# A change to a kernel

A Trainium2 kernel in Tile. Each change is traced through the code before it is run; then its result is given, and at the end why.

## The inputs

From the reference program:

~~~python
D_MODEL = 1024
BATCH = 1
SEQ = 1024
DEPTH = 1
DEC_BATCH = 8
DEC_SEQ = 4
PAST_LEN = 8192
PAGE_SIZE = 128
RET_HEADS = 4
RET_DK = D_MODEL // 8
RET_DV = 2 * RET_DK
RET_QK = RET_HEADS * RET_DK
RET_V = RET_HEADS * RET_DV
RET_CHUNK = 128
ROPE_BASE = 10000.0
SG_GROUPS = 4
SG_GW = D_MODEL // 8
SG_W = SG_GROUPS * SG_GW
SG_CHUNK = 128
X_HEADS = 4
X_DH = D_MODEL // 8
X_W = X_HEADS * X_DH
MEM_LEN = 256
N_BRANCH = 3
D_FF = 2816
CONV_W = 3
EPS = 1e-6
IN_WIDTHS = (RET_QK, RET_QK, RET_V, RET_V, SG_W, SG_W, X_W, N_BRANCH * D_MODEL)
IN_COLS = sum(IN_WIDTHS)
kernel_name = "retention_sgu_memxattn_convffn_step"
F32 = jnp.float32
_first_inputs = setup_inputs
_narrow_inputs = setup_inputs
~~~

The reference program's inputs, by name, type and shape:

~~~text
x_prompt: float32 [1, 1024, 1024]
x_sample: float32 [8, 4, 1024]
mem_prompt: float32 [1, 256, 1024]
state_ret: float32 [1, 8, 4, 128, 256]
state_conv: float32 [1, 8, 2, 5632]
cache_mem_k: float32 [1, 8, 256, 4, 128]
cache_mem_v: float32 [1, 8, 256, 4, 128]
norm_mix_g: float32 [1, 1024]
w_in: float32 [1, 1024, 7680]
b_gate: float32 [1, 3072]
ret_gn_g: float32 [1, 4, 256]
sg_ln_g: float32 [1, 512]
sg_ws: float32 [1, 4, 128, 128]
sg_bs: float32 [1, 4, 128]
mem_norm_g: float32 [1, 1024]
w_mem_kv: float32 [1, 1024, 1024]
w_br_ret: float32 [1, 1024, 1024]
w_br_sg: float32 [1, 512, 1024]
w_br_x: float32 [1, 512, 1024]
w_o: float32 [1, 1024, 1024]
norm_ffn_g: float32 [1, 1024]
w_up: float32 [1, 1024, 5632]
conv_w: float32 [1, 3, 5632]
conv_b: float32 [1, 5632]
w_down: float32 [1, 2816, 1024]
norm_final_g: float32 [1024]
~~~

## The kernel

This version passes the check below. Parts that the changes do not touch are left out, as marked.

~~~python
from collections import deque
from contextlib import ExitStack
import concourse.bass as bass
import concourse.tile as tile
from concourse import mybir
from concourse._compat import with_exitstack
F32 = mybir.dt.float32
F32R = mybir.dt.float32r
AF = mybir.ActivationFunctionType
ALU = mybir.AluOpType
AX = mybir.AxisListType
P = 128
D = 1024
TP = 1024
NSAMP = 32
T = TP + NSAMP
CH = ((0, 384), (384, 384), (768, 288))
H = 4
DK = 128
DV = 256
MEM = 256
NUP = 44
NFF = 22
EPS = 1e-6
NSLOT = 40
# ... lines 26 to 39 stand in the diff
    o += [("gc", 0), ("gc", 1)]
    o += [("bs", j) for j in range(4)]
    for m in range(8):
        if m < 6:
            o += [("gc", m + 2)]
        if m % 2 == 0:
            o += [("bx", m // 2)]
    o += [("ga", m) for m in range(8)]
    o += [("br", m) for m in range(8)]
    o += [("wo", m) for m in range(8)]
# ... lines 50 to 60 left out
SLABS = slab_order()
@with_exitstack
def step_kernel(ctx: ExitStack, tc: tile.TileContext, xT, memT, wslab, cst, ident_d, rope, vec, sgc, sgm, sgs,
                sret, kc, vc, hist, yT, sretp, cstate, ckT, cv, srets, sgv):
    nc = tc.nc
    cp = ctx.enter_context(tc.tile_pool(name="cp", bufs=1))
    wp = ctx.enter_context(tc.tile_pool(name="wp", bufs=1))
    sp = ctx.enter_context(tc.tile_pool(name="sp", bufs=1))
    app = ctx.enter_context(tc.tile_pool(name="app", bufs=2, space=bass.MemoryType.PSUM))
    pctx = ctx.enter_context(ExitStack())
    mpp = pctx.enter_context(tc.tile_pool(name="mpp", bufs=2, space=bass.MemoryType.PSUM))
    dp = ctx.enter_context(tc.tile_pool(name="dp", bufs=1, space=bass.MemoryType.DRAM))
    def slot(name, dt=F32, shape=None):
        return sp.tile(shape or [P, T], dt, tag="S", name=name, bufs=NSLOT)
    def small(name, shape, bufs=2):
        return cp.tile(shape, F32, tag=name, name=name, bufs=bufs)
    def mp():
        return mpp.tile([P, 3, 512], F32, tag="mp", name="mp")
    def ap():
        return app.tile([P, 512], F32, tag="ap", name="ap")
    def dma(out, in_):
        nc.sync.dma_start(out=out, in_=in_)
    def mm(out, l, r, start=True, stop=True):
        nc.tensor.matmul(out=out, lhsT=l, rhs=r, start=start, stop=stop)
    def act(out, in_, func=AF.Identity, scale=1.0, bias=0.0, **kw):
        nc.scalar.activation(out=out, in_=in_, func=func, scale=scale, bias=bias, **kw)
    def vtt(out, a, b, op):
        nc.vector.tensor_tensor(out=out, in0=a, in1=b, op=op)
    def ptt(out, a, b, op):
        nc.gpsimd.tensor_tensor(out=out, in0=a, in1=b, op=op)
    def stt(out, a, s, b, op0, op1):
        nc.vector.scalar_tensor_tensor(out=out, in0=a, scalar=s, in1=b, op0=op0, op1=op1)
    def f(t):
        return t.bitcast(F32)
# ... lines 95 to 98 left out
    raws, hil, wst = {}, {}, {"d": 0, "p": 0, "live": 0}
    def w_dma():
        i = wst["d"]
        if i < len(SLABS) and i - wst["p"] < 2:
            t = wp.tile([P, 1024], F32, tag="wr", name="wr", bufs=2)
            dma(t, wslab[i])
            raws[i] = t
            wst["d"] += 1
    def w_prep():
        i = wst["p"]
# ... lines 109 to 132 stand in the diff
    def step():
        while gens:
            try:
                next(gens[0])
                return True
            except StopIteration:
                gens.popleft()
        return False
    wait = []
    def later(n, fn):
        wait.append([n, fn])
    def hook(w=1.0):
        for e in wait:
            e[0] -= 1
        while wait and wait[0][0] <= 0:
            wait.pop(0)[1]()
        rate[1] += rate[0] * w
        while rate[1] >= 1.0:
            rate[1] -= 1.0
            step()
    def drain():
        while step():
            pass
    def fm(key, ops, kbase=0, free=True, corder=False):
        hi, lo = w_get(key)
        hv = hi.rearrange("p (k c) -> p k c", c=P)
        lv = lo.rearrange("p (k c) -> p k c", c=P)
        ps = mp()
        n = len(ops)
        if corder:
            w_ahead()
            for c, (c0, w) in enumerate(CH):
                for k in range(n):
                    rh, rl = ops[k]
                    for i, (a, r) in enumerate(((hv, rh), (hv, rl), (lv, rh))):
                        mm(ps[:, c, 0:w], a[:, kbase + k, :], r[:, c0:c0 + w],
                           start=(k == 0 and i == 0), stop=(k == n - 1 and i == 2))
                    hook(1.0 / 3)
        else:
            for k in range(n):
                rh, rl = ops[k]
                for i, (a, r) in enumerate(((hv, rh), (hv, rl), (lv, rh))):
                    for c, (c0, w) in enumerate(CH):
                        mm(ps[:, c, 0:w], a[:, kbase + k, :], r[:, c0:c0 + w],
                           start=(k == 0 and i == 0), stop=(k == n - 1 and i == 2))
                if k == 0 or k == 3:
                    w_ahead()
                hook()
        if free:
            w_free(key)
        return ps
    def tm(keys, ops, evac):
        ws = [w_get(k) for k in keys]
        wv = [(a.rearrange("p (k c) -> p k c", c=256), b.rearrange("p (k c) -> p k c", c=256)) for a, b in ws]
        for t in range(9):
            if t % 3 == 0:
                ps = mp()
            M = P if t < 8 else NSAMP
            o = ps[0:M, t % 3, 0:256]
            for k in range(8):
                wh, wl = wv[k // 4]
                ah, al = ops[k]
                sl = slice(t * P, t * P + M)
                mm(o, ah[:, sl], wh[:, k % 4, :], start=(k == 0), stop=False)
                mm(o, ah[:, sl], wl[:, k % 4, :], start=False, stop=False)
                mm(o, al[:, sl], wh[:, k % 4, :], start=False, stop=(k == 7))
                if k == 3 and t < 8:
                    hook()
            if t % 3 == 2:
                for j in range(3):
                    u = t - 2 + j
                    evac(u, ps[0:P if u < 8 else NSAMP, j, 0:256])
            if t == 1:
                w_ahead()
            if t < 8:
# ... lines 208 to 260 stand in the diff
            dma(xr[k], xT[k])
        cosT = slot("cosT")
        sinT = slot("sinT")
        cB = slot("cB")
        dma(ident, ident_d)
# ... lines 266 to 302 stand in the diff
            sw = slot("sw")
            out = slot(name)
            for (a, b) in ((0, 64), (64, 0)):
                for o, i in zip(seg(sw), psv(ps)):
                    nc.scalar.copy(out=o[a:a + 64], in_=i[b:b + 64])
            for o, i, c in zip(seg(out), psv(ps), seg(cosT)):
                vtt(o, i, c, ALU.mult)
            ptt(sw, sw, sinT, ALU.mult)
            vtt(out, out, sw, ALU.add)
            return out
        def silu_evac(ps):
            th = slot("th")
            out = slot("silu")
            scaled(out, ps)
            act(th, out, AF.Tanh, scale=0.5)
            stt(out, th, 1.0, out, ALU.add, ALU.mult)
# ... lines 319 to 327 stand in the diff
            s0 = [slot("s0", shape=[P, 4, DV]) for _ in range(2)]
            for i in range(2):
                dma(s0[i], sret[h, :, 4 * i:4 * i + 4, :])
            qs = qt[:, TP:T]
            ks = kt[:, TP:T]
# ... lines 333 to 338 stand in the diff
                nc.vector.bn_stats(out=bs[0:M], in_=src)
# ... lines 340 to 346 stand in the diff
                rt = slot("rt")
                rts[p] = rt
                for i in range(2):
                    sl = slice((2 * p + i) * P, (2 * p + i + 1) * P)
                    mm(a[:, i * P:(i + 1) * P], kt[:, sl], qt[:, sl])
                for i in range(2):
                    sl = slice((2 * p + i) * P, (2 * p + i + 1) * P)
                    nc.tensor.transpose(a[:, 256 + i * P:256 + (i + 1) * P], kt[:, sl], ident)
                vtt(rt[:, 0:256].rearrange("p (a b) -> p a b", a=2), a[:, 0:256].rearrange("p (a b) -> p a b", a=2),
                    cB[:, CDM + h * P:CDM + (h + 1) * P].unsqueeze(1).to_broadcast([P, 2, P]), ALU.mult)
                act(rt[:, 256:512], a[:, 256:512], scale=cB[:, CKD + h:CKD + h + 1])
            def B(n):
# ... lines 359 to 371 left out
                S[0] = new
                norm_rows(a[:, 256:512], rt[:, 512 + i * DV:512 + (i + 1) * DV], P, cB[:, CEQ + h:CEQ + h + 1])
            def C(p):
                rt = rts.pop(p)
                a = ap()
                for e in range(2):
                    for i in range(2):
                        nc.tensor.transpose(a[:, e * 256 + i * P:e * 256 + (i + 1) * P],
                                            rt[:, 512 + i * DV + e * P:512 + i * DV + (e + 1) * P], ident)
                for e in range(2):
                    stt(ot[e][:, p * 256:(p + 1) * 256], a[:, e * 256:(e + 1) * 256],
                        vecs[:, VGN + 2 * h + e:VGN + 2 * h + e + 1], silu[e][:, p * 256:(p + 1) * 256],
# ... lines 384 to 402 stand in the diff
                    norm_rows(sc[0][0:32, 0:256], st[0:32, 512:768], 32, cB[0:32, CES + h:CES + h + 1])
# ... lines 404 to 410 stand in the diff
                if i % 2:
                    later(2, lambda: dma(srets[h, :, 4 * (i // 2):4 * (i // 2) + 4, :], t))
            def SD():
                a = ap()
                for e in range(2):
                    nc.tensor.transpose(a[:, e * 32:e * 32 + 32], st[0:32, 512 + e * P:512 + (e + 1) * P],
                                        ident[0:32, 0:32])
                for e in range(2):
                    stt(ot[e][:, TP:T], a[:, e * 32:e * 32 + 32],
                        vecs[:, VGN + 2 * h + e:VGN + 2 * h + e + 1], silu[e][:, TP:T], ALU.mult, ALU.mult)
# ... lines 421 to 429 left out
        mops = []
        mss = []
        scr = [dp.tile([P, T], F32, name=f"scr{i}") for i in range(16)]
        scx = [dp.tile([P, T], F32, name=f"scx{i}") for i in range(8)]
        def memprep():
# ... lines 435 to 441 left out
            for i in range(2):
                hi = slot("mh", F32R, [P, 4, MEM])
                lo = slot("ml", F32R, [P, 4, MEM])
                for k in range(4):
                    g = vecs[:, VMN + 4 * i + k:VMN + 4 * i + k + 1]
                    act(hi[:, k, :], mraw[i][:, k, :], scale=g)
                    stt(lo[:, k, :], mraw[i][:, k, :], g, f(hi[:, k, :]), ALU.mult, ALU.subtract)
                    mops.append((hi[:, k, :], lo[:, k, :]))
                    yield
                sq = slot("msq", shape=[P, 4, MEM])
                ptt(sq, mraw[i], mraw[i], ALU.mult)
                yield
                vtt(sq[:, 0:2, :], sq[:, 0:2, :], sq[:, 2:4, :], ALU.add)
                o = s[:, i * MEM:(i + 1) * MEM]
                vtt(o, sq[:, 0, :], sq[:, 1, :], ALU.add)
                if i:
                    vtt(s[:, 0:MEM], s[:, 0:MEM], o, ALU.add)
# ... lines 459 to 543 stand in the diff
        sgS = slot("sgS")
        dma(sgC[:, 0:640], sgc[:, 0:640])
        dma(sgW[:, 0:1024], sgc[:, 640:1664])
        dma(sgS[:, 0:160], sgm)
        dma(sgS[0:32, 256:384], sgs)
        vt = lambda t: vg[t // 2][:, t % 2, :] if t < 8 else sgS[0:32, 512:1024]
        def sg_setup():
            vtt(sgW[:, 0:512].rearrange("p (a b) -> p a b", a=4), sgW[:, 0:512].rearrange("p (a b) -> p a b", a=4),
                sgS[:, 0:128].unsqueeze(1).to_broadcast([P, 4, P]), ALU.mult)
            vtt(sgS[0:32, 256:384].rearrange("p (a b) -> p a b", a=4),
                sgS[0:32, 256:384].rearrange("p (a b) -> p a b", a=4),
                sgS[0:32, 128:160].unsqueeze(1).to_broadcast([32, 4, 32]), ALU.mult)
# ... lines 556 to 558 left out
        def ln_row(t):
            M = P if t < 8 else 32
# ... lines 561 to 596 left out
        def kc_load(h):
            if h < H:
                kcl[h] = [slot("kc", shape=[P, 4, MEM]) for _ in range(2)]
                for i in range(2):
                    dma(kcl[h][i], kc[h, :, 4 * i:4 * i + 4, :])
        def vc_load(h):
            if h < H:
                vcl[h] = [slot("vc", shape=[P, 4, 2, P]) for _ in range(2)]
                for i in range(2):
                    dma(vcl[h][i], vc[h, :, 4 * i:4 * i + 4])
        def xattn(h):
            KT, VM = ktv
            q = xq[h]
            kcs = kcl.pop(h)
            vcs = vcl.pop(h)
            ox = slot("ox")
# ... lines 613 to 619 stand in the diff
                sm = small("xsm", [P, 2])
                rc = small("xrc", [P, 2])
                nc.vector.tensor_reduce(out=mx[0:M, 0:n], in_=src, axis=AX.X, op=ALU.max, negate=True)
                for i in range(n):
                    act(dst[:, i, :], src[:, i, :], AF.Exp, bias=mx[0:M, i:i + 1], accum_out=sm[0:M, i:i + 1])
                nc.vector.reciprocal(out=rc[0:M, 0:n], in_=sm[0:M, 0:n])
                for i in range(n):
                    nc.vector.tensor_scalar(out=dst[:, i, :], in0=dst[:, i, :], scalar1=rc[0:M, i:i + 1],
                                            scalar2=None, op0=ALU.mult)
# ... lines 629 to 686 left out
        def reload(idx, dst):
            raw = {}
# ... lines 689 to 697 left out
        scale = float(DK) ** -0.5
        def sv_unit(fh):
            def sv_evac(t, o):
                act(vt(t)[:, fh * 256:(fh + 1) * 256], o, AF.Gelu_apprx_tanh,
                    scale=rtok[0:P if t < 8 else NSAMP, t:t + 1])
# ... lines 703 to 711 left out
        rate[0] = 1.0
# ... lines 713 to 738 left out
        drain()
        rate[0] = 0.5
# ... lines 741 to 743 left out
        drain()
        rate[0] = 0.0
# ... lines 746 to 751 left out
        rate[0] = 1.0
        for m in range(8):
            if m < 6:
                thc.append(gate(("gc", m + 2), 2, m + 2))
            drain()
# ... lines 757 to 759 left out
        raw = {}
# ... lines 761 to 772 left out
        rate[0] = 1.0
# ... lines 774 to 787 left out
        drain()
        mops = []
# ... lines 790 to 802 left out
        ssq = slot("ssq")
        for m in range(8):
            ps = fm(("wo", m), mops)
            x2 = xres.pop(m)
            for o, i in zip(seg(x2), psv(ps)):
                stt(o, i, 0.5, o, ALU.mult, ALU.add)
            hh, hl = slot("hh", F32R), slot("hl", F32R)
            g = vecs[:, VNF + m:VNF + m + 1]
            act(hh, x2, scale=g)
            stt(hl, x2, g, f(hh), ALU.mult, ALU.subtract)
            h2.append((hh, hl))
            dma(scx[m], x2)
            if m == 0:
                ptt(ssq, x2, x2, ALU.mult)
            else:
                sq = slot("sq")
                ptt(sq, x2, x2, ALU.mult)
# ... lines 820 to 833 stand in the diff
        coll = slot("coll", shape=[P, NUP, 18])
        hsl = slot("hist")
        dma(hsl[:, 0:NUP * 16], hist)
        hv_ = hsl[:, 0:NUP * 16].rearrange("p (m b j) -> p m b j", b=8, j=2)
        x2t = []
        def conv(mt, ps):
            z = slot("z")
            zs = small("zs", [P, 8, 6], 2)
            nc.gpsimd.memset(z[:, 0:2], 0.0)
            nc.gpsimd.tensor_copy(zs[:, :, 0:2], hv_[:, mt])
            vtt(z[:, 2:770].rearrange("p (a b) -> p a b", a=2), ps[:, 0:2, 0:384],
                rst[:, 0:768].rearrange("p (a b) -> p a b", a=2), ALU.mult)
# ... lines 846 to 852 left out
            def steps():
                act(c[:, 0:TP], z[:, 2:1026], scale=w(2), bias=b)
                act(cs, zs[:, :, 2:6], scale=w(2), bias=b)
                nc.gpsimd.tensor_copy(coll[:, mt, 0:2], z[:, 1024:1026])
                nc.gpsimd.tensor_copy(coll[:, mt, 2:18].rearrange("p (b j) -> p b j", b=8), zs[:, :, 4:6])
                yield
                for j in (1, 0):
                    stt(c[:, 0:TP], z[:, j:j + TP], w(j), c[:, 0:TP], ALU.mult, ALU.add)
                    stt(cs, zs[:, :, j:j + 4], w(j), cs, ALU.mult, ALU.add)
                    yield
            return c, steps()
        acts = {}
        def gated_act(j, ca, ga, cb, gb):
# ... lines 866 to 872 stand in the diff
                ps = fm(("up", j), h2)
                if j == 0:
                    early["ps"] = ps
                    ps = fm(("up", NFF), h2)
                    drain()
                    ca, ga = early["a"]
                    cb, gb = conv(NFF, ps)
                    for _ in ga:
                        pass
                    act(ca, ca, AF.Gelu_apprx_tanh)
                    gens.append(gated_act(j, ca, ga, cb, gb))
                    continue
                ca, ga = conv(j, ps)
# ... lines 886 to 891 left out
                drain()
                gens.append(gated_act(j, ca, ga, cb, gb))
        def dn_get(g):
            ws = []
            for j in (2 * g, 2 * g + 1):
                hi, lo = w_get(("dn", j))
                ws.append((hi.rearrange("p (k c) -> p k c", c=P), lo.rearrange("p (k c) -> p k c", c=P)))
            return ws
        def terms(g, ws):
            r = []
            for x in range(2):
                ah, al = acts[2 * g + x]
                r += [(ws[x][0], ah), (ws[x][0], al), (ws[x][1], ah)]
            return r
        def dn_free(g):
            for j in (2 * g, 2 * g + 1):
                w_free(("dn", j))
                del acts[j]
        def down(g):
            ws = dn_get(g)
            tr = terms(g, ws)
            for m in range(8):
                ps = mp()
                for i, (a, r) in enumerate(tr):
                    for c, (c0, w) in enumerate(CH):
                        mm(ps[:, c, 0:w], a[:, m, :], r[:, c0:c0 + w], start=(i == 0), stop=(i == 5))
                for o, i in zip(seg(x2t[m]), psv(ps)):
                    vtt(o, o, i, ALU.add)
                if m == 1:
                    w_ahead()
# ... lines 922 to 973 stand in the diff
    c = np.zeros((P, NC_), np.float32)
    dk = float(DK) ** -0.5
    blk = (np.arange(32)[:, None] // 4 == np.arange(32)[None, :] // 4)
    ti = np.arange(32) % 4
    bm = (np.arange(32)[:, None] // 4 == np.arange(8)[None, :])
    for h in range(H):
        e = np.exp(-(n + 1.0) * lg[h])
        c[:, CDM + h * P:CDM + (h + 1) * P] = np.where(n[None, :] >= n[:, None], e[:, None] * dk, 0.0)
        c[:, CKD + h] = np.exp((127.0 - n) * lg[h]) * dk
# ... lines 983 to 990 stand in the diff
    ang = (pos[None, :] * inv[:, None]).astype(np.float32).astype(np.float64)
    co, si = np.cos(ang), np.sin(ang)
    rope = np.stack([np.concatenate([co, co]), np.concatenate([-si, si])]).astype(np.float32)
    sgm = np.zeros((P, 160), np.float32)
    sgm[:, 0:128] = n[None, :] >= n[:, None]
    sgm[0:32, 128:160] = blk & (ti[None, :] >= ti[:, None])
    return c, rope, sgm
def _layout(np, i):
    a = {k: np.asarray(v) for k, v in i.items()}
    g = lambda k: a[k][0]
    x = np.concatenate([a["x_prompt"][0], a["x_sample"].reshape(NSAMP, D)], 0)
# ... lines 1002 to 1004 left out
    w_in, mkv = g("w_in"), g("w_mem_kv")
    col = {"q": 0, "k": 512, "v": 1024, "g": 2048, "su": 3072, "sv": 3584, "xq": 4096,
           "ga": 4608, "gb": 5632, "gc": 6656}
    S = np.empty((len(SLABS), P, 1024), np.float32)
    def ktile(w, rows, cols):
        return w[rows[0]:rows[1], cols[0]:cols[1]].reshape(-1, P, cols[1] - cols[0]).transpose(1, 0, 2).reshape(P, -1)
    for n, key in enumerate(SLABS):
        t = key[0]
        m = key[1]
        full = (0, 1024)
        c128 = (m * P, m * P + P)
# ... lines 1016 to 1022 stand in the diff
            S[n] = ktile(w_in, full, (col[t] + m * P, col[t] + m * P + P))
        elif t in ("bs", "bx"):
            w = g("w_br_sg") if t == "bs" else g("w_br_x")
            S[n, :, 0:512] = ktile(w, (0, 512), (2 * m * P, 2 * m * P + P))
            S[n, :, 512:1024] = ktile(w, (0, 512), (2 * m * P + P, 2 * m * P + 2 * P))
        elif t == "br":
            S[n] = ktile(g("w_br_ret"), full, c128)
        elif t == "wo":
            S[n] = ktile(g("w_o"), full, c128)
        elif t == "up":
            S[n] = ktile(g("w_up"), full, c128)
# ... lines 1034 to 1042 left out
    ws, bs = g("sg_ws"), g("sg_bs")
# ... lines 1044 to 1082 left out
~~~

## The check

Each version is built for the chip and then run in the instruction-level simulator with its race detector on. The run must end, and the outputs must be finite and agree with the reference within bounds. A version can fail by a data race, a semaphore race, a deadlock, NaN or inf, wrong values, a read of memory that it has not written, or a refusal by the build. The simulator fills memory that was never written with NaN and refuses most reads of bytes that still belong to an earlier tile. Tile gives a tile its slot at its first write; tiles of one tag take their slots in the order in which the code first writes them, while other ready work may be reordered; a deadlock over slots is found when the kernel is built.

## Change 1, to the kernel above

~~~diff
--- before.py
+++ after.py
@@ -26,14 +26,14 @@
 VNM, VMN, VBG, VGN, VNF, VFN = 0, 8, 16, 40, 48, 56
 VCW, VCB = 64, 64 + 3 * NUP
 NV = VCB + NUP
-CDM, CQM, CDS, CKD, CEQ, CKS, CES = 0, 512, 768, 896, 900, 904, 936
-NC_ = 940
+CDM, CQM, CDS, CKD, CEQ, CKS, CES, CKM = 0, 512, 768, 896, 900, 904, 908, 912
+NC_ = 920
 def slab_order():
     o = []
     for h in range(H):
         o += [("q", h), ("k", h), ("g", 2 * h), ("g", 2 * h + 1), ("v", h, 0), ("v", h, 1)]
-    o += [("km", m) for m in range(4)] + [("vm", j) for j in range(4)]
-    o += [("su", m) for m in range(4)]
+    o += [("su", 0), ("km", 0), ("km", 1), ("su", 1), ("km", 2), ("km", 3)]
+    o += [("su", 2), ("vm", 0, 0), ("vm", 0, 1), ("su", 3), ("vm", 1, 0), ("vm", 1, 1)]
     o += [("sv", 0, 0), ("sv", 0, 1), ("xq", 0), ("sv", 1, 0), ("sv", 1, 1)]
     o += [("xq", m) for m in range(1, 4)]
     o += [("gb", m) for m in range(8)]
@@ -109,24 +109,28 @@
         while wst["d"] <= i:
             w_dma()
         raw = raws.pop(i)
-        hi = wp.tile([P, 1024], F32R, tag="wh", name="wh", bufs=3)
-        lo = wp.tile([P, 1024], F32R, tag="wl", name="wl", bufs=3)
+        if i < len(SLABS) - 1:
+            hi = wp.tile([P, 1024], F32R, tag="wh", name="wh", bufs=3)
+            lo = wp.tile([P, 1024], F32R, tag="wl", name="wl", bufs=3)
+        else:
+            hi, lo = slot("whs", F32R, [P, 1024]), slot("wls", F32R, [P, 1024])
+            wst["live"] -= 1
         nc.scalar.copy(out=hi, in_=raw)
-        (vtt if i % 2 and SLABS[i][0] in ("km", "vm") else ptt)(lo, raw, f(hi), ALU.subtract)
+        (vtt if i < 2 or SLABS[i][0] in ("km", "vm") and i % 2 else ptt)(lo, raw, f(hi), ALU.subtract)
         hil[SLABS[i]] = (hi, lo)
         wst["p"] += 1
         wst["live"] += 1
         w_dma()
     def w_get(key):
         while key not in hil:
-            assert wst["live"] < 3, key
+            assert wst["live"] < 3 or key in SLABS[-1:], key
             w_prep()
         return hil[key]
     def w_free(key):
         del hil[key]
         wst["live"] -= 1
     def w_ahead():
-        if wst["live"] < 3 and wst["p"] < len(SLABS):
+        if wst["live"] < 3 and wst["p"] < len(SLABS) - 1:
             w_prep()
     gens = deque()
     rate = [0.0, 0.0]
@@ -208,53 +212,70 @@
                 hook()
         for k in keys:
             w_free(k)
-    def split(src, name):
+    def split(src, name, sub=ptt):
         hi = slot(name + "h", F32R)
         lo = slot(name + "l", F32R)
         nc.scalar.copy(out=hi, in_=src)
-        ptt(lo, src, f(hi), ALU.subtract)
+        sub(lo, src, f(hi), ALU.subtract)
         return hi, lo
     def tcols(j):
         return (j * P, P) if j < 8 else (TP, NSAMP)
-    def rstd_tok(ssq, js, dst):
-        js = list(js)
+    def rstd_cols(src, w, dst, s3, fine=False):
+        hi, lo = s3[:, 0:w], s3[:, w:2 * w]
+        nc.scalar.copy(out=hi, in_=src)
+        vtt(lo, src, f(hi), ALU.subtract)
+        yield
         a = ap()
-        for j in js:
-            c0, w = tcols(j)
-            mm(a[0:w, j:j + 1], ssq[:, c0:c0 + w], ones)
-        grp = [(P, [j for j in js if j < 8]), (NSAMP, [j for j in js if j == 8])]
-        for w, g in grp:
-            if g:
-                s = slice(g[0], g[-1] + 1)
-                nc.vector.tensor_scalar(out=dst[0:w, s], in0=a[0:w, s], scalar1=1.0 / D, scalar2=EPS,
-                                        op0=ALU.mult, op1=ALU.add)
-                ptt(dst[0:w, s], dst[0:w, s], nhalf[0:w, s], ALU.pow)
-    def rstd_bc(src, js, out=None):
-        a = ap()
-        js = list(js)
-        base = tcols(js[0])[0]
-        end = base
-        for j in js:
-            c0, w = tcols(j)
-            mm(a[:, c0 - base:c0 - base + w], src[0:w, j:j + 1].to_broadcast([w, P]), ident[0:w, 0:w])
-            end = c0 + w
-        if out is None:
-            nc.scalar.copy(out=rst[:, base:end], in_=a[:, 0:end - base])
-        return a
+        mm(a[:, 0:w], ones, hi, stop=False)
+        mm(a[:, 0:w], ones, lo, start=False)
+        t = slot("rn")
+        ms, y2 = t[:, 0:w], t[:, w:2 * w]
+        act(dst, a[:, 0:w], AF.Abs_reciprocal_sqrt, scale=1.0 / D, bias=epst)
+        nc.vector.tensor_scalar(out=ms, in0=a[:, 0:w], scalar1=1.0 / D, scalar2=EPS, op0=ALU.mult, op1=ALU.add)
+        if fine:
+            yield
+        vtt(y2, dst, dst, ALU.mult)
+        vtt(y2, y2, ms, ALU.mult)
+        if fine:
+            yield
+        nc.vector.tensor_scalar(out=y2, in0=y2, scalar1=-0.5, scalar2=1.5, op0=ALU.mult, op1=ALU.add)
+        vtt(dst, dst, y2, ALU.mult)
+        yield
+    def rstd_all(src):
+        hi, lo = slot("rsh", F32R), slot("rsl", F32R)
+        nc.scalar.copy(out=hi, in_=src)
+        vtt(lo, src, f(hi), ALU.subtract)
+        yield
+        yield
+        ms, y2 = slot("rms"), slot("ry2")
+        for c0, w in CH:
+            a = ap()
+            mm(a[:, 0:w], ones, hi[:, c0:c0 + w], stop=False)
+            mm(a[:, 0:w], ones, lo[:, c0:c0 + w], start=False)
+            act(rst[:, c0:c0 + w], a[:, 0:w], AF.Abs_reciprocal_sqrt, scale=1.0 / D, bias=epst)
+            nc.vector.tensor_scalar(out=ms[:, c0:c0 + w], in0=a[:, 0:w], scalar1=1.0 / D, scalar2=EPS,
+                                    op0=ALU.mult, op1=ALU.add)
+            yield
+        vtt(y2, rst, rst, ALU.mult)
+        vtt(y2, y2, ms, ALU.mult)
+        nc.vector.tensor_scalar(out=y2, in0=y2, scalar1=-0.5, scalar2=1.5, op0=ALU.mult, op1=ALU.add)
+        vtt(rst, rst, y2, ALU.mult)
+        yield
     def scaled(t, ps):
         for o, i, r in zip(seg(t), psv(ps), seg(rst)):
             vtt(o, i, r, ALU.mult)
     with tc.manual_schedule():
         vecs = cp.tile([P, NV], F32, name="vecs")
         ident = cp.tile([P, P], F32, name="ident")
-        ones = cp.tile([P, 1], F32, name="ones")
+        ones = cp.tile([P, P], F32R, name="ones")
+        epst = cp.tile([P, 1], F32, name="epst")
         nhalf = cp.tile([P, 9], F32, name="nhalf")
         rst = cp.tile([P, T], F32, name="rst")
         rtok = cp.tile([P, 9], F32, name="rtok")
         xr = [slot("xr") for _ in range(8)]
         dma(vecs, vec)
+        dma(xr[0], xT[0])
         w_dma()
-        dma(xr[0], xT[0])
         dma(xr[1], xT[1])
         w_dma()
         for k in range(2, 8):
@@ -266,37 +287,54 @@
         dma(cosT, rope[0])
         dma(sinT, rope[1])
         dma(cB[:, 0:NC_], cst)
-        nc.vector.memset(ones, 1.0)
         nc.vector.memset(nhalf, -0.5)
+        warm = cp.tile([P, 9], F32, name="warm")
+        act(warm, nhalf)
+        nc.vector.memset(f(ones), 1.0)
+        nc.vector.memset(epst, EPS)
         hops = [(slot("hh", F32R), slot("hl", F32R)) for _ in range(8)]
-        sst = slot("sst")
-        w_prep()
         for k in range(8):
             hh, hl = hops[k]
             g = vecs[:, VNM + k:VNM + k + 1]
             act(hh, xr[k], scale=g)
             stt(hl, xr[k], g, f(hh), ALU.mult, ALU.subtract)
-            sq = slot("sq") if k else sst
-            if k % 2:
-                ptt(sq, xr[k], xr[k], ALU.mult)
-            else:
-                act(sq, xr[k], AF.Square)
-            if k:
-                vtt(sst, sst, sq, ALU.add)
+            if k == 0:
+                w_prep()
+        sst = xr[7]
         nc.vector.tensor_scalar(out=vecs[:, VBG:VBG + 32], in0=vecs[:, VBG:VBG + 32], scalar1=0.5, scalar2=None,
                                 op0=ALU.mult)
         def xnorm():
-            for _ in range(9):
-                yield
-            rstd_tok(sst, range(9), rtok)
+            for _ in range(5):
+                yield
+            for k in range(8):
+                act(xr[k], xr[k], AF.Square)
+                for a, b in {2: ((1, 0),), 4: ((3, 2), (3, 1)), 6: ((5, 4), (5, 3)), 7: ((7, 6), (7, 5))}.get(k, ()):
+                    vtt(xr[a], xr[a], xr[b], ALU.add)
+                yield
+            for _ in range(8):
+                yield
+            yield from rstd_all(sst)
+            early["g"] = silu_evac(early["ps"])
+            yield
+            vtt(early["q"], early["q"], rst, ALU.mult)
+            vtt(early["k"], early["k"], rst, ALU.mult)
             yield
             for j in range(3):
-                rstd_bc(rtok, range(3 * j, 3 * j + 3))
+                a = ap()
+                for i in range(3):
+                    t = 3 * j + i
+                    c0 = t * P
+                    w = min(P, T - c0)
+                    nc.tensor.transpose(a[0:w, i * P:(i + 1) * P], rst[:, c0:c0 + w], ident)
+                n = 3 if j < 2 else 2
+                nc.vector.tensor_copy(rtok[:, 3 * j:3 * j + n], a[:, 0:384].rearrange("p (a b) -> p a b", b=P)[:, 0:n, 0])
+                if j == 2:
+                    nc.vector.tensor_copy(rtok[0:NSAMP, 8:9], a[0:NSAMP, 256:257])
                 yield
             vtt(cosT, cosT, rst, ALU.mult)
+            yield
             vtt(sinT, sinT, rst, ALU.mult)
             yield
-            early["q"] = rope_evac(early["ps"], "q")
         early = {}
         gens.append(xnorm())
         def rope_evac(ps, name):
@@ -319,9 +357,8 @@
             return out
         gam = [1.0 - 2.0 ** (-5 - h) for h in range(H)]
         outq = []
-        def retention(h, qt, kt, silu, V, st):
+        def retention(h, qt, kt, silu, V, st, s3):
             V8 = lambda n: V[n // 4][:, (n % 4) * 256:(n % 4) * 256 + 256]
-            vs = st[0:NSAMP, 256:512]
             ot = [slot("ort"), slot("ort")]
             rts = {}
             S = [None]
@@ -333,6 +370,7 @@
             qm = st[:, 0:256].rearrange("p (b t) -> p b t", b=8)
             kdm = [None]
             def norm_rows(src, dst, M, eps):
+                nc.scalar.copy(out=dst, in_=src)
                 bs = small("bst", [P, 6])
                 mv = small("mv", [P, 2])
                 rs = small("grs", [P, 1])
@@ -340,7 +378,7 @@
                 nc.vector.bn_aggr(out=mv[0:M], in_=bs[0:M])
                 ptt(rs[0:M], mv[0:M, 1:2], eps, ALU.add)
                 ptt(rs[0:M], rs[0:M], nhalf[0:M, 0:1], ALU.pow)
-                nc.vector.tensor_scalar(out=dst, in0=src, scalar1=mv[0:M, 0:1], scalar2=rs[0:M],
+                nc.vector.tensor_scalar(out=dst, in0=dst, scalar1=mv[0:M, 0:1], scalar2=rs[0:M],
                                         op0=ALU.subtract, op1=ALU.mult)
             def A(p):
                 a = ap()
@@ -384,19 +422,24 @@
                         ALU.mult, ALU.mult)
             def SA():
                 a = ap()
-                mm(a[0:32, 0:32], ks, qs)
-                nc.tensor.transpose(a[0:32, 128:256], ks, ident)
-                kdm[0] = slot("kdm", shape=[P, 8, P])
-                vtt(st[0:32, 768:800], a[0:32, 0:32], cB[0:32, CDS + 32 * h:CDS + 32 * h + 32], ALU.mult)
-                vtt(kdm[0][0:32], a[0:32, 128:256].unsqueeze(1).to_broadcast([32, 8, P]),
-                    cB[0:32, CKS + 8 * h:CKS + 8 * h + 8].unsqueeze(2).to_broadcast([32, 8, P]), ALU.mult)
-                ptt(qm, qs.unsqueeze(1).to_broadcast([P, 8, 32]),
+                ks3 = st[:, 928:1024]
+                nc.vector.tensor_copy(ks3.rearrange("p (a b) -> p a b", a=3), ks.unsqueeze(1).to_broadcast([P, 3, NSAMP]))
+                mm(a[0:96, 0:32], ks3, qs)
+                nc.tensor.transpose(a[0:96, 128:256], ks3, ident)
+                kdm[0] = slot("kdm", F32R, [P, 8, P])
+                vtt(st[0:96, 768:800], a[0:96, 0:32], cB[0:96, CDS + 32 * h:CDS + 32 * h + 32], ALU.mult)
+                act(st[0:96, 800:928], a[0:96, 128:256], scale=cB[0:96, CKS + h:CKS + h + 1])
+                nc.scalar.copy(out=s3[0:96, 256:416], in_=st[0:96, 768:928])
+                vtt(s3[64:96, 256:416], st[64:96, 768:928], f(s3[64:96, 256:416]), ALU.subtract)
+                vtt(kdm[0][0:96], f(s3[0:96, 288:416]).unsqueeze(1).to_broadcast([96, 8, P]),
+                    cB[0:96, CKM:CKM + 8].unsqueeze(2).to_broadcast([96, 8, P]), ALU.mult)
+                vtt(qm, qs.unsqueeze(1).to_broadcast([P, 8, 32]),
                     cB[:, CQM:CQM + 256].rearrange("p (b t) -> p b t", b=8), ALU.mult)
             sc = [None]
             def SC(i):
                 if i == 0:
                     sc[0] = ap()
-                    mm(sc[0][0:32, 0:256], st[0:32, 768:800], vs, stop=False)
+                    mm(sc[0][0:32, 0:256], s3[0:96, 256:288], s3[0:96, 0:256], stop=False)
                 for b in range(4 * i, 4 * i + 4):
                     mm(sc[0][0:32, 0:256], qm[:, b, :], s0[i][:, b % 4, :], start=False, stop=(b == 7))
                 if i == 1:
@@ -404,7 +447,7 @@
             def SB(i):
                 a = ap()
                 for j in range(2):
-                    mm(a[:, j * DV:(j + 1) * DV], kdm[0][0:32, 2 * i + j, :], vs)
+                    mm(a[:, j * DV:(j + 1) * DV], kdm[0][0:96, 2 * i + j, :], s3[0:96, 0:256])
                 t = s0[i // 2]
                 o = t[:, (2 * i) % 4:(2 * i) % 4 + 2, :].rearrange("p a b -> p (a b)")
                 stt(o, o, gam[h] ** 4, a, ALU.mult, ALU.add)
@@ -459,85 +502,105 @@
                 yield
         for h in range(H):
             rate[0] = 25.5 / 32 if h else 1.0
-            ps = fm(("q", h), hops)
+            qt = rope_evac(fm(("q", h), hops), "q")
+            if h == 0:
+                early["q"] = qt
+            kt = rope_evac(fm(("k", h), hops), "k")
+            if h == 0:
+                early["k"] = kt
+            ps = fm(("g", 2 * h), hops)
             if h:
-                qt = rope_evac(ps, "q")
-                kt = rope_evac(fm(("k", h), hops), "k")
+                s0 = silu_evac(ps)
             else:
                 early["ps"] = ps
-                ps = fm(("k", h), hops)
-                drain()
-                qt = early["q"]
-                kt = rope_evac(ps, "k")
-            silu = [silu_evac(fm(("g", 2 * h + e), hops)) for e in range(2)]
+            ps = fm(("g", 2 * h + 1), hops)
+            while h == 0 and "g" not in early:
+                step()
+            silu = [s0 if h else early["g"], silu_evac(ps)]
             drain()
             V = [slot("V") for _ in range(2)]
             st = slot("st")
-            def v_evac(t, o, V=V, st=st):
+            s3 = slot("s3", F32R)
+            def v_evac(t, o, V=V, st=st, s3=s3):
                 if t < 8:
                     act(V[t // 4][:, (t % 4) * 256:(t % 4) * 256 + 256], o, scale=rtok[:, t:t + 1])
                 else:
-                    act(st[0:NSAMP, 256:512], o, scale=rtok[0:NSAMP, 8:9])
+                    r = rtok[0:NSAMP, 8:9]
+                    for b in (0, 32, 64):
+                        act(s3[b:b + 32, 0:256], o, scale=r)
+                    act(st[32:64, 256:512], o, scale=r)
+                    vtt(s3[32:64, 0:256], st[32:64, 256:512], f(s3[32:64, 0:256]), ALU.subtract)
             if h == H - 1:
                 gens.append(memprep())
                 rate[0] = 1.0
             tm((("v", h, 0), ("v", h, 1)), hops, v_evac)
             drain()
-            gens.append(retention(h, qt, kt, silu, V, st))
-        rate[0] = 0.8
+            gens.append(retention(h, qt, kt, silu, V, st, s3))
         kt_m = slot("ktm", shape=[P, 4, MEM])
         v_m = slot("vm", shape=[P, 2, 512])
         mrs = cp.tile([P, 2], F32, name="mrs")
-        rstd_tok(mss[0], range(2), mrs)
         mbc = slot("mbc")
-        ps1 = mp()
-        ps = mp()
-        for m in range(4):
+        def mem_norm():
+            mr3 = slot("mr3", F32R)
+            yield from rstd_cols(mss[0][:, 0:MEM], MEM, mbc[:, 0:MEM], mr3)
+            a = ap()
+            for i in range(2):
+                nc.tensor.transpose(a[:, i * P:(i + 1) * P], mbc[:, i * P:(i + 1) * P], ident)
+            nc.vector.tensor_copy(mrs, a[:, 0:256].rearrange("p (a b) -> p a b", b=P)[:, :, 0])
+            yield
+        def k_unit(m):
             hi, lo = w_get(("km", m))
             hv = hi.rearrange("p (k c) -> p k c", c=P)
             lv = lo.rearrange("p (k c) -> p k c", c=P)
-            o = ps1[:, m, 0:MEM] if m < 3 else ps[:, 2, 0:MEM]
+            ps = mp()
+            o = ps[:, 0, 0:MEM]
             for k in range(8):
                 rh, rl = mops[k]
                 for i, (a, r) in enumerate(((hv, rh), (hv, rl), (lv, rh))):
                     mm(o, a[:, k, :], r, start=(k == 0 and i == 0), stop=(k == 7 and i == 2))
-                if k == 1 or k == 5:
+                if k == 1:
                     w_ahead()
                 if k % 4 == 3:
                     hook()
             w_free(("km", m))
-            if m == 2:
-                nc.scalar.copy(out=mbc[:, 0:MEM], in_=rstd_bc(mrs, range(2), out=mbc)[:, 0:MEM])
-                vtt(kt_m[:, 0:3, :], ps1[:, 0:3, 0:MEM], mbc[:, 0:MEM].unsqueeze(1).to_broadcast([P, 3, MEM]), ALU.mult)
-        for j in range(4):
-            hi, lo = w_get(("vm", j))
-            hv = hi.rearrange("p (k c) -> p k c", c=512)
-            lv = lo.rearrange("p (k c) -> p k c", c=512)
-            for k in range(2):
-                kk = 2 * j + k
-                ah, al = mops[kk]
-                for t in range(2):
-                    ts_ = slice(t * P, (t + 1) * P)
-                    mm(ps[:, t, :], ah[:, ts_], hv[:, k, :], start=(kk == 0), stop=False)
-                    mm(ps[:, t, :], ah[:, ts_], lv[:, k, :], start=False, stop=False)
-                    mm(ps[:, t, :], al[:, ts_], hv[:, k, :], start=False, stop=(kk == 7))
-                w_ahead()
-                hook()
-            w_free(("vm", j))
-        vtt(kt_m[:, 3, :], ps[:, 2, 0:MEM], mbc[:, 0:MEM], ALU.mult)
-        for t in range(2):
-            act(v_m[:, t, :], ps[:, t, :], scale=mrs[:, t:t + 1])
-        dma(ckT, kt_m)
-        dma(cv, v_m)
-        ktv = [kt_m.rearrange("p a b -> p (a b)"), v_m.rearrange("p a b -> p (a b)")]
+            vtt(kt_m[:, m, :], o, mbc[:, 0:MEM], ALU.mult)
+        def v_unit(m):
+            keys = (("vm", m, 0), ("vm", m, 1))
+            wv = [[x.rearrange("p (k c) -> p k c", c=256) for x in w_get(k)] for k in keys]
+            ps = mp()
+            for t in range(2):
+                o = ps[:, t, 0:256]
+                for k in range(8):
+                    wh, wl = wv[k // 4]
+                    ah, al = [x[:, t * P:(t + 1) * P] for x in mops[k]]
+                    mm(o, ah, wh[:, k % 4, :], start=(k == 0), stop=False)
+                    mm(o, ah, wl[:, k % 4, :], start=False, stop=False)
+                    mm(o, al, wh[:, k % 4, :], start=False, stop=(k == 7))
+                    if k % 4 == 3:
+                        hook()
+                if t == 0:
+                    w_ahead()
+            for k in keys:
+                w_free(k)
+            vtt(v_m[:, :, m * 256:(m + 1) * 256], ps[:, 0:2, 0:256], mrs.unsqueeze(2).to_broadcast([P, 2, 256]), ALU.mult)
         su = []
+        rate[0] = 27 / 40
+        gens.appendleft(mem_norm())
         for m in range(4):
             ps = fm(("su", m), hops)
             t = slot("su")
             scaled(t, ps)
             act(t, t, AF.Gelu_apprx_tanh)
             su.append(t)
+            if m < 2:
+                k_unit(2 * m)
+                k_unit(2 * m + 1)
+            else:
+                v_unit(m - 2)
         drain()
+        later(2, lambda: dma(ckT, kt_m))
+        later(2, lambda: dma(cv, v_m))
+        ktv = [kt_m.rearrange("p a b -> p (a b)"), v_m.rearrange("p a b -> p (a b)")]
         vg = [slot("vg", shape=[P, 2, 512]) for _ in range(4)]
         sgC = slot("sgC")
         sgW = slot("sgW")
@@ -613,7 +676,7 @@
             ys = slot("ys")
             qm = ys[:, 0:256].rearrange("p (b t) -> p b t", b=8)
             qmask = cB[:, CQM:CQM + 256].rearrange("p (b t) -> p b t", b=8)
-            ptt(qm, q[:, TP:T].unsqueeze(1).to_broadcast([P, 8, 32]), qmask, ALU.mult)
+            vtt(qm, q[:, TP:T].unsqueeze(1).to_broadcast([P, 8, 32]), qmask, ALU.mult)
             xt = {}
             def soft(src, dst, M, n):
                 mx = small("xmx", [P, 2])
@@ -820,14 +883,9 @@
                 vtt(ssq, ssq, sq, ALU.add)
             xload(m + 2)
         def fnorm():
-            for _ in range(8):
-                yield
-            rstd_tok(ssq, range(9), rtok)
-            yield
-            yield
-            for j in range(3):
-                rstd_bc(rtok, range(3 * j, 3 * j + 3))
-                yield
+            for _ in range(3):
+                yield
+            yield from rstd_all(ssq)
             early["a"] = conv(0, early["ps"])
         gens.append(fnorm())
         rate[0] = 1.0
@@ -866,7 +924,7 @@
             yield from gb
             vtt(ca, ca, cb, ALU.mult)
             yield
-            acts[j] = split(ca, "ac")
+            acts[j] = split(ca, "ac", vtt if j == NFF - 1 else ptt)
             yield
         def up(g):
             for j in (2 * g, 2 * g + 1):
@@ -922,52 +980,86 @@
                 step()
             dn_free(g)
         G = NFF // 2
+        FG = 2
         up(0)
         for m in range(8):
             x2t.append(slot("x2"))
             dma(x2t[m], scx[m])
         for g in range(1, G):
             up(g)
-            down(g - 1)
-        drain()
-        dma(cstate, coll)
-        pctx.close()
-        tp_ = ctx.enter_context(tc.tile_pool(name="tpp", bufs=6, space=bass.MemoryType.PSUM))
+            if g <= G - FG:
+                down(g - 1)
         ssf = slot("ssf")
-        rsy = cp.tile([P, 9], F32, name="rsy")
-        ws = dn_get(G - 1)
-        tr = terms(G - 1, ws)
-        FCH = ((0, 512, range(0, 4)), (512, 256, range(4, 6)), (768, 288, range(6, 9)))
+        rsy = slot("rsy")
+        sy3 = slot("sy3", F32R)
+        FCH = ((0, 512), (512, 288), (800, 256))
         def fin(c):
-            c0, w, js = FCH[c]
-            rstd_tok(ssf, js, rsy)
-            yield
-            a = rstd_bc(rsy, js, out=rsy)
-            for m in range(8):
-                y = slot("y")
-                stt(y[:, 0:w], x2t[m][:, c0:c0 + w], vecs[:, VFN + m:VFN + m + 1], a[:, 0:w], ALU.mult, ALU.mult)
-                dma(yT[m, :, c0:c0 + w], y[:, 0:w])
-                if m % 4 == 3:
-                    yield
-        for c, (c0, w, js) in enumerate(FCH):
-            for m in range(8):
-                ps = tp_.tile([P, 512], F32, tag="tp", name="tp")
-                for i, (a, r) in enumerate(tr):
-                    mm(ps[:, 0:w], a[:, m, :], r[:, c0:c0 + w], start=(i == 0), stop=(i == 5))
-                o = x2t[m][:, c0:c0 + w]
-                vtt(o, o, ps[:, 0:w], ALU.add)
-                if m == 0:
-                    act(ssf[:, c0:c0 + w], o, AF.Square)
+            c0, w = FCH[c]
+            r = rsy[:, c0:c0 + w]
+            if c < 2:
+                yield
+            yield from rstd_cols(ssf[:, c0:c0 + w], w, r, sy3, fine=True)
+            for m in range(0, 8, 2):
+                y = slot("y", shape=[P, 2, 512])
+                for i in range(2):
+                    if i or c < 2:
+                        ptt(y[:, i, 0:w], x2t[m + i][:, c0:c0 + w], r, ALU.mult)
+                    else:
+                        stt(y[:, i, 0:w], x2t[m + i][:, c0:c0 + w], vecs[:, VFN + m + i:VFN + m + i + 1], r,
+                            ALU.mult, ALU.mult)
+                if c == 2:
+                    dma(yT[m:m + 2, :, c0:c0 + w].rearrange("m p t -> p m t"), y[:, :, 0:w])
                 else:
-                    sq = slot("sq")
-                    act(sq[:, 0:w], o, AF.Square)
-                    ptt(ssf[:, c0:c0 + w], ssf[:, c0:c0 + w], sq[:, 0:w], ALU.add)
-                if m >= 2:
-                    step()
+                    later(2, lambda m=m, y=y: dma(yT[m:m + 2, :, c0:c0 + w].rearrange("m p t -> p m t"),
+                                                  y[:, :, 0:w]))
+                yield
+        trs = []
+        def fin_evac(c, us, pss):
+            c0, w = FCH[c]
+            sl = slice(c0, c0 + w)
+            sqs = {}
+            for m in us:
+                vtt(x2t[m][:, sl], x2t[m][:, sl], pss[m], ALU.add)
+            for m in us:
+                sqs[m] = ssf[:, sl] if m == 0 else slot("sq")[:, 0:w]
+                act(sqs[m], x2t[m][:, sl], AF.Square)
+            for m in us:
+                if m:
+                    vtt(ssf[:, sl], ssf[:, sl], sqs[m], ALU.add)
+            for m in us:
+                if c < 2 or m % 2:
+                    act(x2t[m][:, sl], x2t[m][:, sl], scale=vecs[:, VFN + m:VFN + m + 1])
+        rate[0] = 1.0
+        for c, (c0, w) in enumerate(FCH):
+            for ms in ((range(0, 6), (6, 7)) if c == 0 else (range(0, 3), range(3, 6), (6, 7))):
+                pss = {}
+                for m in ms:
+                    if m % 3 == 0:
+                        ps = mp()
+                    pss[m] = ps[:, m % 3, 0:w]
+                if c == 2 and 7 in pss:
+                    pss[7] = ap()[:, 0:w]
+                for x in range(FG):
+                    if c == 0 and m == 5:
+                        while wst["p"] < len(SLABS):
+                            w_prep()
+                        if x == FG - 1:
+                            drain()
+                            act(warm, vecs[:, 0:9], AF.Abs_reciprocal_sqrt)
+                            dma(cstate, coll)
+                        trs.append(terms(G - FG + x, dn_get(G - FG + x)))
+                    for m in ms:
+                        for i, (a, r) in enumerate(trs[x]):
+                            mm(pss[m], a[:, m, :], r[:, c0:c0 + w], start=(x == 0 and i == 0),
+                               stop=(x == FG - 1 and i == 5))
+                        if x == FG - 1:
+                            if m % 3 == 2 or m == 7 or (m == 6 and c == 2):
+                                fin_evac(c, [u for u in ms if m - m % 3 <= u <= m and (c < 2 or m < 7 or u == 7)], pss)
+                            if c:
+                                hook()
             drain()
             gens.append(fin(c))
         drain()
-        dn_free(G - 1)
 def _consts(np):
     lg = np.log1p(-2.0 ** (-5.0 - np.arange(4))).astype(np.float32).astype(np.float64)
     n = np.arange(P)
@@ -983,8 +1075,11 @@
         c[:, CEQ + h] = EPS * np.exp(-2.0 * (n + 1.0) * lg[h])
         es = np.exp(-(ti + 1.0) * lg[h])
         c[0:32, CDS + 32 * h:CDS + 32 * h + 32] = np.where(blk & (ti[None, :] >= ti[:, None]), es[:, None] * dk, 0.0)
-        c[0:32, CKS + 8 * h:CKS + 8 * h + 8] = bm * (np.exp((3.0 - ti) * lg[h]) * dk)[:, None]
+        c[0:32, CKS + h] = np.exp((3.0 - ti) * lg[h]) * dk
         c[0:32, CES + h] = EPS * np.exp(-2.0 * (ti + 1.0) * lg[h])
+    c[0:32, CKM:CKM + 8] = bm
+    for a, b in ((CDS, CDS + 128), (CKS, NC_)):
+        c[32:64, a:b] = c[64:96, a:b] = c[0:32, a:b]
     c[:, CQM:CQM + 256] = bm.T.reshape(1, 256)
     inv = np.power(np.float32(10000.0), -np.arange(0, DK, 2, dtype=np.float32) / np.float32(DK))
     pos = np.concatenate([np.arange(TP), 8192 + ti]).astype(np.float32)
@@ -1016,7 +1111,7 @@
         if t == "km":
             S[n] = ktile(mkv, full, c128)
         elif t == "vm":
-            S[n] = ktile(mkv, (m * 256, m * 256 + 256), (512, 1024))
+            S[n] = ktile(mkv, (key[2] * 512, key[2] * 512 + 512), (512 + m * 256, 768 + m * 256))
         elif t in ("v", "sv"):
             S[n] = ktile(w_in, (key[2] * 512, key[2] * 512 + 512), (col[t] + m * 256, col[t] + m * 256 + 256))
         elif t in col:
~~~

### Trace

1. The hunks, in the diff's order.
 - Constants: `CKS` shrinks to one column per head, `CKM` is new, `NC_` goes from 940 to 920. Slab order interleaves `su` with `km`/`vm`.
 - `w_prep`/`w_get`/`w_ahead`: the last slab goes into two tag-"S" slots.
 - `split` takes a subtract function. `rstd_tok`/`rstd_bc` become `rstd_cols`/`rstd_all` (`ap` banks, `rst`, slots).
 - Setup: `ones` becomes [P,P] F32R; `epst` and `warm` are new; `xr` is squared in place; `xnorm` is rewritten.
 - `retention`: a 96-row stacked `s3`, `kdm` in F32R, and `norm_rows` through a copy.
 - Head loop and memory K/V: `early` handling, `mem_norm`, `k_unit`, `v_unit`, two `later` DMAs.
 - `xattn` mask product on VectorE; `fnorm` shortened; `gated_act` subtract choice.
 - Tail: `FG = 2`, `fin`, `fin_evac`, new loops over `FCH`, `yT` stores, `dn_free` gone. `_consts` and `_layout` follow.

2. Constants. `CES` = 908..911 and `CKM` = 912..919, so `NC_` = 920 fits. SA reads `cB[0:96, CDS..]`, `cB[0:96, CKS+h]` and `cB[0:96, CKM:CKM+8]`. Rows 32..95 of those columns come from `c[32:64, a:b] = c[64:96, a:b] = c[0:32, a:b]` over 768..895 and 904..919. All are written.

3. Does the stacked product give the right value? `v_evac` puts hi into rows 0, 32 and 64 of `s3[:,0:256]`, then rows 32:64 become lo. SA copies hi of scores and keys to 96 rows, then rows 64:96 become lo. Contracting 96 rows gives hi·hi + hi·lo(v) + lo(k)·hi. Both SBUF inputs of each subtract start in the same quadrant (32 with 32, 64 with 64). `st` columns 256:512, 512:768, 768:928 and 928:1024 do not overlap. This is sound.

4. Can `xnorm` ask for `early["ps"]` too soon? At rate 1.0, q, k and g0 give 8 hooks each, 24 steps. `xnorm` yields 5+8+8 = 21 times, then `rstd_all` yields at 22, 23, three chunks 24 to 26, and 27. Step 28 runs `silu_evac(early["ps"])`, in the fourth hook of g1, after the assignment. Steps 29 to 32 scale q and k and fill `rtok`; `cosT` is scaled in the drain, after the unscaled ropes of q and k. g0 and g1 hold the two `mp` tiles. This closes.

5. Sum of squares: k=2 adds 0 into 1; k=4 adds 2 and 1 into 3; k=6 adds 4 and 3 into 5; k=7 adds 6 and 5 into 7. `sst = xr[7]` holds all eight. The Newton line y(1.5 − 0.5·ms·y²) is correct. `epst` and `ones` are memset before their first read. `ones` is filled through `f(ones)`; 1.0 is unaffected by rounding, and whether the builder objects is not shown.

6. Space. 40 slots × 4224 = 168,960 bytes; `wr`, `wh`, `wl` 8 × 4096 = 32,768; `vecs` 960, `ident` 512, `ones` 512, `rst` 4224; the small tiles shown come to about 1 KiB. That is near 209,000 of the about 212,992 bytes the Trainium skill's SBUF page leaves usable. Growth is about 0.5 KiB, so a new refusal is unlikely. PSUM is 2 + 6 = 8 banks, and the `tpp` pool is gone.

7. Slots under tag "S". `s3` adds one per head, and `su` tiles now overlap the last head's retention. A rough count there (16 `hops`, `cB`, 4 `mops`, `mbc`, `ktm`, 2 `su`, 8 head tiles, 2 `s0`, `kdm`, `rt`, `ort`) is close to 40. The order of A, B, SA and SB is in lines left out, so no overflow can be shown.

8. Memory units. `("vm", m, half)` holds 512 rows × 256 columns, matching `_layout`'s `key[2] * 512` and `512 + m * 256`. `gens.appendleft(mem_norm())` puts it first: 3 steps within the 8 hooks of su 0 at 27/40 (5 steps). `mbc` and `mrs` therefore precede `k_unit(0)` and `v_unit`.

9. Last slab. The last four slabs used are dn 18..21. The first three take the three `wh` buffers, the fourth takes slots; `live` is reduced then raised, staying at 3. `w_ahead` stops before the last slab, and the `while wst["p"] < len(SLABS)` loop at x=0 finishes it. In the first group m is 5 after both the allocation loop and the x=0 loop, so `trs` gets two entries, and `drain()` finishes `acts[21]` before the second.

10. `fin_evac` sets. c=0 and c=1: {0,1,2}, {3,4,5}, {6,7}. c=2: the last group splits into {6} and {7}, with 7 in an `ap` bank. Scaling by `VFN` is done for c<2 or odd m, and `fin` uses `stt` only for even m at c=2. Each element is scaled once.

11. When are the `yT` stores issued? For c<2 each goes through `later(2, lambda m=m, y=y: dma(...))`. Only `hook` lowers the counts and pops; `drain` is `while step(): pass` and never touches `wait`. Hooks in the tail come from `if c: hook()` under `x == FG - 1`: eight for c=1, eight for c=2.

12. Steps of `fin(0)` in c=1: 1 is the first yield; 2 hi/lo; 3 the sums; 4 and 5 the Newton part; 6, 7, 8 write y for m=0, 2, 4; the drain does m=6. A hook lowers counts before it steps. m=0 is queued at hook 6, goes to 1 at hook 7 and is popped at hook 8. m=2 pops at hook 1 of c=2, m=4 and m=6 at hook 2. Chunk 0 is complete.

13. Steps of `fin(1)` in c=2 are the same. m=0 is queued at hook 6 and popped at hook 8, the last. m=2, queued at hook 7, is left at 1. m=4, queued at hook 8, is left at 2. m=6 is queued in the drain at 2. Could something later pop them? What follows is `gens.append(fin(2))` and the final `drain()`. `fin(2)` uses direct `dma` calls and calls no hook. The next line is `def _consts(np):`. A carried fraction in `rate[1]` is below 1, so it cannot give a second step per hook.

14. So three stores are never emitted: `yT[2:8, :, 512:800]` has no writer. `fin(2)` covers 800:1056 and `fin(0)` covers 0:512. Output memory never written holds NaN in the simulator, and the check requires finite outputs.

15. Ranking. The missing stores are certain on every schedule, since they are decided while the Python code runs. A slot deadlock at build (step 7) would come earlier but is only possible. The forecast is a run that ends with NaN in `yT`, rows 2 to 7, columns 512 to 799.

Verdict before the run: it produces NaN or inf (chance of passing: 4 in 100).

### Result

The version produced NaN or inf.

~~~text
output 0 (1, 1024, 1024): relative error nan (under 2e-2 is asked for); farthest at (0, 512, 256): nan for 0.6660199761390686; 221184 of 1048576 elements are not finite
output 1 (8, 4, 1024): relative error 3.802e-05 (under 2e-2 is asked for); farthest at (5, 0, 445): -1.2150392532348633 for -1.2155715227127075
output 2 (1, 1, 4, 128, 256): relative error 7.193e-06 (under 2e-2 is asked for); farthest at (0, 0, 3, 2, 52): -1.1666820049285889 for -1.1668727397918701
output 3 (1, 1, 2, 5632): relative error 1.344e-06 (under 2e-2 is asked for); farthest at (0, 0, 1, 5522): -3.345856189727783 for -3.345871925354004
output 4 (1, 1, 256, 4, 128): relative error 4.381e-07 (under 2e-2 is asked for); farthest at (0, 0, 86, 0, 108): 2.3977391719818115 for 2.3977296352386475
output 5 (1, 1, 256, 4, 128): relative error 4.384e-07 (under 2e-2 is asked for); farthest at (0, 0, 49, 2, 86): -6.293654441833496 for -6.293644905090332
output 6 (1, 8, 4, 128, 256): relative error 5.505e-05 (under 2e-2 is asked for); farthest at (0, 3, 1, 2, 235): -0.4239376485347748 for -0.4235025942325592
output 7 (1, 8, 2, 5632): relative error 2.430e-05 (under 2e-2 is asked for); farthest at (0, 5, 1, 3272): 7.449278354644775 for 7.448858261108398
output 8 (1, 8, 4, 512): relative error 6.101e-07 (under 2e-2 is asked for); farthest at (0, 4, 0, 372): 7.819701671600342 for 7.819718837738037
~~~

## Trying a fix

Steps 13 and 14 found it. Output 0 has 221184 = 6 × 128 × 288 bad elements, the chunk `(512, 288)` of `yT` rows 2 to 7; (0, 512, 256) is its first token and row m = 2. The queued stores must be issued once `fin(1)` has run out.

~~~diff
--- before.py
+++ after.py
@@ -1060,4 +1060,6 @@
             drain()
             gens.append(fin(c))
+        while wait:
+            wait.pop(0)[1]()
         drain()
 def _consts(np):
~~~

The loop's last `drain()` finishes `fin(1)`, so `wait` then holds the stores for m = 2, 4 and 6, and the new loop issues all three before `fin(2)` starts. Each lambda binds its own `m` and `y`, and `c0`, `w` stay those of `fin(1)`. Three `y` slots now live until their stores end, but the stores precede the next slot requests, so no deadlock is expected. Every other output already agreed, which leaves little for the fault to hide. Chance of passing: 95 in 100.

The patched version passed the check.

The pass confirms that the flush supplies the stores left in `wait` once the drain for c=2 has finished `fin(1)`, and that three more `y` slots held until their stores bring no deadlock or race. The patched version was not run on a chip. The patch cures the fault: the missing stores now exist, the countdown stays for the pairs that hooks reach, and no part of the change is given up.

## Why change 1 failed

The deciding rule comes from the printed helpers: a function handed to `later` runs only when `hook` pops it, and `drain` is `while step(): pass`, so a store still queued after the last hook is never emitted. Before the change `fin` called `dma(yT[m, :, c0:c0 + w], y[:, 0:w])` directly, so a drain was enough. On a chip (not run) the program would equally lack these DMAs, so that part of the output would not hold the result.

The trace in hindsight. The forecast was right, by the true cause. Step 11 decided it: "Only `hook` lowers the counts and pops". Steps 12 and 13 count which pairs remain, and step 14 names the range that the message bears out.

Step 7 rested on the left-out order of A, B, SA and SB, and step 9 on the left-out order of the `dn` slabs. The runs settle these doubts: the kernel built and ended, so there was no slot deadlock, no space refusal and no refusal of the memset through `f(ones)`. The other outputs agree to 5.505e-05 or better, which supports steps 3 and 8. The patched version leaves all those places as the change wrote them.

To carry over. When a change moves stores into a countdown queue that only a hook in the matmul loops advances, count the hooks left after the last enqueue and look for a flush before the kernel ends.
